# A change to a kernel

A Trainium2 kernel in raw Bass. Each change is traced through the code before it is run; then its result is given, and at the end why.

## The inputs

From the reference program:

~~~python
D_MODEL = 1024
BATCH = 1
SEQ = 512
DEPTH = 1
D_A = D_MODEL
CONV_A_WIDTH = 3
D_R = (D_MODEL * 5) // 4
N_RG_BLOCKS = 10
RG_BLOCK = D_R // N_RG_BLOCKS
CONV_R_WIDTH = 4
RG_C = 8.0
SPLITS = (D_A, 2 * D_A, 3 * D_A, 3 * D_A + D_R, 3 * D_A + 2 * D_R, 3 * D_A + 2 * D_R + D_MODEL)
D_IN = 3 * D_A + 2 * D_R + 2 * D_MODEL
N_EXPERTS = 16
N_GROUPS = 4
EXPERTS_PER_GROUP = N_EXPERTS // N_GROUPS
TOP_K = 2
D_FF_EXPERT = D_MODEL // 2
DN_ALPHA = (2.0 * DEPTH) ** 0.25
DN_BETA = (8.0 * DEPTH) ** -0.25
LN_EPS = 1e-5
kernel_name = 'hybrid_conv_rglru_grouped_moe_deepnorm'
_drawn_inputs = setup_inputs
def setup_inputs(seed: int = 0) -> dict:
    key = jax.random.key(seed)
    ks = jax.random.split(key, 24)
    def nrm(k, shape, scale):
        return jax.random.normal(k, shape, jnp.float32) * scale
    u = jax.random.uniform(ks[10], (DEPTH, D_R), jnp.float32, minval=0.9, maxval=0.999)
    p = u ** (1.0 / RG_C)
    rg_lambda = jnp.log(p) - jnp.log1p(-p)
    return {
        'x': nrm(ks[0], (BATCH, SEQ, D_MODEL), 1.0),
        'w_in': nrm(ks[1], (DEPTH, D_MODEL, D_IN), D_MODEL ** -0.5),
        'conv_a_w': nrm(ks[2], (DEPTH, CONV_A_WIDTH, D_A), CONV_A_WIDTH ** -0.5),
        'w_branch_a': nrm(ks[3], (DEPTH, D_A, D_MODEL), DN_BETA * D_A ** -0.5),
        'conv_r_w': nrm(ks[4], (DEPTH, CONV_R_WIDTH, D_R), CONV_R_WIDTH ** -0.5),
        'conv_r_b': nrm(ks[5], (DEPTH, D_R), 0.01),
        'w_rg_a': nrm(ks[6], (DEPTH, N_RG_BLOCKS, RG_BLOCK, RG_BLOCK), RG_BLOCK ** -0.5),
        'b_rg_a': nrm(ks[7], (DEPTH, N_RG_BLOCKS, RG_BLOCK), 0.01),
        'w_rg_x': nrm(ks[8], (DEPTH, N_RG_BLOCKS, RG_BLOCK, RG_BLOCK), RG_BLOCK ** -0.5),
        'b_rg_x': nrm(ks[9], (DEPTH, N_RG_BLOCKS, RG_BLOCK), 0.01),
        'rg_lambda': rg_lambda,
        'w_branch_r': nrm(ks[11], (DEPTH, D_R, D_MODEL), DN_BETA * D_R ** -0.5),
        'w_out': nrm(ks[12], (DEPTH, D_MODEL, D_MODEL), DN_BETA * D_MODEL ** -0.5),
        'ln1_g': 1.0 + nrm(ks[13], (DEPTH, D_MODEL), 0.02),
        'ln1_b': nrm(ks[14], (DEPTH, D_MODEL), 0.02),
        'w_router': nrm(ks[15], (D_MODEL, N_EXPERTS), D_MODEL ** -0.5),
        'b_router': nrm(ks[16], (N_EXPERTS,), 0.01),
        'w_exp_gate': nrm(ks[17], (DEPTH, N_EXPERTS, D_MODEL, D_FF_EXPERT), D_MODEL ** -0.5),
        'w_exp_up': nrm(ks[18], (DEPTH, N_EXPERTS, D_MODEL, D_FF_EXPERT), D_MODEL ** -0.5),
        'w_exp_down': nrm(ks[19], (DEPTH, N_EXPERTS, D_FF_EXPERT, D_MODEL), DN_BETA * D_FF_EXPERT ** -0.5),
        'ln2_g': 1.0 + nrm(ks[20], (DEPTH, D_MODEL), 0.02),
        'ln2_b': nrm(ks[21], (DEPTH, D_MODEL), 0.02),
    }
def setup_inputs(seed=0):
    import zlib
    import numpy as np
    out = dict(_drawn_inputs(seed))
    spreads = {}
    factors = {'b_rg_a': 84.043, 'b_rg_x': 32.393, 'ln2_g': 25.722, 'ln2_b': 23.947, 'conv_r_b': 2.717}
    for name, (base, spread) in spreads.items():
        noise = np.random.default_rng([zlib.crc32(name.encode()), seed]).standard_normal(out[name].shape)
        drawn = base * np.exp(spread * noise) if base else spread * noise
        out[name] = __import__('jax').numpy.asarray(drawn.astype(out[name].dtype))
    for name, factor in factors.items():
        out[name] = (out[name] * factor).astype(out[name].dtype)
    return out
~~~

## The kernel

This version passes the check below. Parts that the changes do not touch are left out, as marked.

~~~python
from contextlib import ExitStack
import concourse.bass as bass
from concourse import mybir
P = 128
F32 = mybir.dt.float32
F32R = mybir.dt.float32r
BF16 = mybir.dt.bfloat16
I32 = mybir.dt.int32
U32 = mybir.dt.uint32
ACT = mybir.ActivationFunctionType
ALU = mybir.AluOpType
AX = mybir.AxisListType.X
# ... lines 13 to 19 left out
        self.eng, self.sem, self.n = eng, sem, 0
    def link(self, ins):
        ins.then_inc(self.sem, 1)
        self.n = self.n + 1
        self.eng.wait_ge(self.sem, self.n)
# ... lines 25 to 30 left out
def trunk_moe(nc, x, w_in, conv_a_w, w_branch_a, conv_r_w, conv_r_b, w_rg_a, b_rg_a, w_rg_x, b_rg_x,
              rg_lambda, w_branch_r, w_out, ln1_g, ln1_b, w_router, b_router,
              w_exp_gate, w_exp_up, w_exp_down, ln2_g, ln2_b, out):
    _, S, D = x.shape
    DR = conv_r_b.shape[1]
    NE, DF = w_exp_gate.shape[1], w_exp_gate.shape[3]
    GRP = 4
    NG = NE // GRP
    KD, KR, KF = D // P, DR // P, DF // P
    TT = S // P
    ALPHA = 2.0 ** 0.25
    BLOCKS = NE + (2 * S - 1) // (P + 1)
    ROWS = 2 * S
    assert (S, D, DR, NE, DF) == (512, 1024, 1280, 16, 512)
    COL_H, COL_B, COL_C = 0, D, 2 * D
# ... lines 46 to 55 left out
    HALVES = 2
    SH = S // HALVES
    CHUNKS = HALVES * KD // 2
# ... lines 59 to 64 left out
    x1d = nc.dram_tensor("x1d", (ROWS + P, D), F32, kind="Internal").ap()
    ys = nc.dram_tensor("ys", (ROWS + P, D), F32, kind="Internal").ap()
    tab = nc.dram_tensor("tab", (BLOCKS * P, 2), I32, kind="Internal").ap()
    with ExitStack() as ctx:
        base = (nc.sbuf_base + 31) // 32 * 32
        def at(name, kib, shape, dt=F32):
            return nc.alloc_sbuf_tensor_at(name, shape, dt, offset=base + int(kib * KIB))
        def sem(name):
            return ctx.enter_context(nc.semaphore(name))
# ... lines 74 to 86 left out
        rows = at("rows", 102, [P, P])
# ... lines 88 to 100 left out
        x1 = at("x1", 186, [P, TT, D])
        ident = at("ident", 202, [P, P])
        before = at("before", 202.5, [P, P])
        ones = at("ones", 203, [P, P])
        chan = at("chan", 203.5, [P, P])
        wr = at("wr", 204, [P, KD, NE])
        decay = at("decay", 204.5, [P, 8, KR])
        brow = at("brow", 204.875, [P, NE])
        iota_e = at("iota_e", 204.9375, [P, NE])
# ... lines 110 to 113 left out
        slots = at("slots", 206.25, [P, P], BF16)
# ... lines 115 to 117 left out
        plan = at("plan", 205.25, [P, 8], I32)
        pick0 = at("pick0", 204.84375, [P, 4], U32)
        cur = at("cur", 205.28125, [P, 2], I32)
        keys = at("keys", 205.3125, [P, 3, TT])
        tokid = at("tokid", 205.375, [P, TT, 2], BF16)
# ... lines 123 to 128 left out
        chosen = at("chosen", 155.75, [P, 2, TT, NE])
# ... lines 130 to 160 stand in the diff
        small_landed = sem("small_landed")
        masks = sem("masks")
# ... lines 163 to 208 left out
        o_l = sem("o_l")
        o_done = sem("o_done")
        ln1_landed = sem("ln1_landed")
# ... lines 212 to 217 stand in the diff
        logit_done = sem("logit_done")
# ... lines 219 to 223 left out
        plan_done = sem("plan_done")
# ... lines 225 to 231 stand in the diff
        scat = sem("scat")
# ... lines 233 to 240 left out
        d_lo = sem("d_lo")
# ... lines 242 to 247 stand in the diff
        silu_done = sem("silu_done")
# ... lines 249 to 260 left out
        C_CA = lambda k, j: k * KD + j
# ... lines 262 to 268 stand in the diff
                if s < 4:
                    sp.wait_ge(gu_lo, b * 4 + (s - 3))
                else:
                    sp.wait_ge(d_lo, b * 2 + (s - 5))
            if expert is not None:
                sp.wait_ge(gu_lo, 4 * NE)
            e = b if expert is None else expert
            w = (w_exp_gate, w_exp_up, w_exp_down)[s // 2]
            w = w[0, e] if isinstance(e, int) else w[0, ds(e, 1)].rearrange("a k n -> (a k) n")
            if s < 4:
                src = w.rearrange("(k p) n -> p k n", p=P)[:, 4 * (s % 2):4 * (s % 2) + 4, :]
            else:
                src = w.rearrange("(k p) n -> p k n", p=P)[:, :, (s - 4) * DF:(s - 3) * DF]
            sp.dma_start(est[s][:], src).then_inc(e_landed[s], 16)
        @block.sync
        def _(sp):
# ... lines 285 to 309 left out
            for src, n in ((conv_a_w[0].rearrange("k (j c) -> (k j) c", c=P), 3 * KD),
# ... lines 311 to 317 stand in the diff
            load_rg(1, 1)
            sp.dma_start(wr[:], w_router.rearrange("(k p) e -> p k e", p=P)).then_inc(small_landed, 16)
            sp.dma_start(brow[:], b_router.rearrange("(a e) -> a e", a=1).to_broadcast([P, NE])
                         ).then_inc(small_landed, 16)
# ... lines 322 to 351 left out
            for s in range(2):
                load_expert(sp, 0, s)
# ... lines 354 to 372 stand in the diff
            with sp.Fori(3, NE) as b:
# ... lines 374 to 399 left out
        def _(pool):
# ... lines 401 to 419 left out
            nc.gpsimd.iota(tokid[:, :, 1], pattern=[[P, TT]], base=0, channel_multiplier=0,
                           allow_small_or_imprecise_dtypes=True).then_inc(masks, 1)
            nc.gpsimd.iota(vacant[:, :, 0], pattern=[[1, P]], base=ROWS,
                           channel_multiplier=0).then_inc(masks, 1)
            nc.gpsimd.memset(vacant[:, :, 1], 0).then_inc(masks, 1)
            pool.wait_ge(masks, 10)
            pool.wait_ge(tile_done, 20)
            pool.dma_start(tab.rearrange("(b p) w -> b p w", p=P), vacant[0:BLOCKS]).then_inc(tab_cleared, 16)
            pool.dma_start(x1d[ROWS:ROWS + P, :], zero[:]).then_inc(trash_zeroed, 16)
            pool.wait_ge(tab_cleared, 16)
            pool.wait_ge(trash_zeroed, 16)
            def gather(b, idx):
                pool.indirect_dma_start(out=xe[b % 2][:], out_offset=None, in_=x1d,
                                        in_offset=bass.IndirectOffsetOnAxis(ap=idx, axis=0),
                                        bounds_check=ROWS - 1, oob_is_err=False).then_inc(xe_landed[b % 2], 16)
            def scatter(b, idx):
                pool.wait_ge(y_evac, b * 2 + 2)
# ... lines 437 to 459 stand in the diff
                if b >= 4:
# ... lines 461 to 463 left out
            pool.wait_ge(plan_done, 2)
# ... lines 465 to 481 left out
        def _(pe):
# ... lines 483 to 508 left out
            pe.wait_ge(xt_lo, 2)
# ... lines 510 to 516 stand in the diff
                for k in range(K):
# ... lines 518 to 521 left out
                    mm = pe.matmul(bank, s_lo[:, k, :], m_hi[:, k, :], start=False, stop=(k == K - 1))
# ... lines 523 to 563 left out
            for N0, bank, moving, read, K in (
# ... lines 565 to 569 left out
                if N0 == N_GA:
# ... lines 571 to 576 stand in the diff
                n = KR if N0 == N_YR else KD
# ... lines 578 to 581 left out
                with pe.Fori(1, n // 2) as i:
# ... lines 583 to 589 stand in the diff
                for k in range(KD):
                    if t == 0:
                        if h == 0:
# ... lines 593 to 642 stand in the diff
                for q in range(t):
# ... lines 644 to 646 left out
            for q in range(TT):
                mm = pe.matmul(psB[1][:, TT * NE:(TT + 1) * NE], ones_b[:], sel[:, q, :],
                               start=(q == 0), stop=(q == TT - 1))
            mm.then_inc(pos_done, 1)
            def rows_t(b, p, landed, count):
                pe.wait_ge(landed, count)
                if not (isinstance(b, int) and b == 0):
                    pe.wait_ge(xe_l, b)
                for k in range(KD):
# ... lines 656 to 672 stand in the diff
                pe.wait_ge(h_done, b + 1)
                if not first:
                    pe.wait_ge(h_l, b)
                for k in range(KF):
                    mm = pe.transpose(psC[1][:, 0, k * P:(k + 1) * P], hb[:, k * P:(k + 1) * P], ident[:])
                mm.then_inc(h_t, 1)
            def down(b, first=False):
                pe.wait_ge(h_l, b + 1)
                for s in range(2):
# ... lines 682 to 684 left out
                    for k in range(KF):
                        pe.matmul(psB[s], hT_hi[:, k, :], ehi[4 + s][:, k, :], start=(k == 0), stop=False)
                        pe.matmul(psB[s], hT_hi[:, k, :], elo[4 + s][:, k, :], start=False, stop=False)
# ... lines 688 to 708 stand in the diff
                gate_up(b)
                rows_t(b + 1, p, landed, count)
                down(b - 1)
# ... lines 712 to 718 stand in the diff
            hidden_t(NE - 1)
            down(NE - 1)
            pe.wait_ge(plan_done, 2)
# ... lines 722 to 742 left out
        def _(act):
# ... lines 744 to 805 left out
            with act.Fori(0, KD // 2) as i:
                for q in range(2):
                    j, m = 2 * i + q, 3 * q
                    N = lambda n: (6 * i + (N_A + m + n), 3 * i + (N_A + m + n) // 2)
# ... lines 810 to 878 left out
            def e_round(b, s, first=False):
                act.wait_ge(e_landed[s], b * 16 + 16)
                if not first:
                    if s < 4:
                        act.wait_ge(gu_used, b * 4 + (s - 3))
                    else:
# ... lines 885 to 893 stand in the diff
# ... lines 894 to 897 left out
            e_round(0, 1, first=True)
# ... lines 899 to 924 stand in the diff
                    act.wait_ge(h_done, b)
                A(sg[:], psA[0], ACT.Silu).then_inc(silu_done, 1)
            def hidden_round(b, first=False):
                act.wait_ge(h_t, b + 1)
                if not first:
                    act.wait_ge(d_used, b * 2)
                A(hT_hi[:], psC[1][:, 0, :].rearrange("p (k c) -> p k c", c=P), ACT.Copy).then_inc(h_h, 1)
            def y_out(b, s):
                act.wait_ge(d_used, b * 2 + (s + 1))
                if b < 2:
                    act.wait_ge(lists_landed, 16)
                else:
# ... lines 937 to 957 stand in the diff
            y_out(NE - 2, 0)
# ... lines 959 to 983 left out
        def _(dve):
# ... lines 985 to 1066 left out
            def gated_conv(i):
                for q in range(2):
                    j, m = 2 * i + q, 3 * q
                    N = 6 * i + (N_A + m)
# ... lines 1071 to 1089 left out
            def branch_a(i):
                for p in range(2):
                    lo(2 * i + (N_BA + p + 2), p)
                    if p == 0:
                        dve.wait_ge(sq_done, i + 1)
                        q = ds(i * QC, QC)
                        chain.link(V.scalar_tensor_tensor(tf[:, q], zf[:, q], 1.0, tf[:, q], ALU.add, ALU.mult))
# ... lines 1097 to 1102 stand in the diff
                    chain.link(V.tensor_tensor_scan(_tile(zbuf, j), _tile(zbuf, j), _tile(ibuf, j), 0.0,
# ... lines 1104 to 1126 left out
            def gr(i, last):
                for p in range(2):
                    lo(2 * i + (N_GR + p + 2), p, K=KR if last else KD)
# ... lines 1130 to 1135 stand in the diff
                h, q = c // (KD // 2), c % (KD // 2)
                dve.wait_ge(o_h, c + 1)
                V.tensor_tensor(o_lo[h][:, 2 * q:2 * q + 2, :], o_st[c % 3][:], o_hi[h][:, 2 * q:2 * q + 2, :],
                                ALU.subtract).then_inc(o_l, 1)
# ... lines 1140 to 1150 left out
            def e_rest(b, s):
                if s < 4:
                    dve.wait_ge(gu_hi, b * 4 + (s + 1))
                else:
                    dve.wait_ge(d_hi, b * 2 + (s - 3))
                V.tensor_tensor(elo[s][:], est[s][:], ehi[s][:], ALU.subtract).then_inc(gu_lo if s < 4 else d_lo, 1)
# ... lines 1157 to 1163 stand in the diff
                chain.link(V.bn_aggr(st1[:, t, 12:14], st1[:, t, 0:12].rearrange("p (a c) -> p a c", c=6)))
                V.tensor_scalar(st1[:, t, 14:15], st1[:, t, 13:14], LN_EPS, 0.25, ALU.add, ALU.mult).then_inc(var_done, 1)
                dve.wait_ge(std_done, t + 1)
                chain.link(V.reciprocal(st1[:, t, 16:17], st1[:, t, 15:16]))
# ... lines 1168 to 1177 stand in the diff
            def variance(u, n, count, eps=LN_EPS):
                dve.wait_ge(stats_done, count)
                for v in range(u, u + n):
                    ins = V.bn_aggr(stat[:, 24 + 2 * v:26 + 2 * v],
                                    stat[:, 12 * v:12 * v + 12].rearrange("p (a c) -> p a c", c=6))
                chain.link(ins)
                for v in range(u, u + n):
                    ins = V.tensor_scalar(stat[:, 28 + v:29 + v], stat[:, 25 + 2 * v:26 + 2 * v], eps, 0.25,
# ... lines 1186 to 1211 left out
            dve.wait_ge(ln1_landed, 32)
# ... lines 1213 to 1220 stand in the diff
                chain.link(V.tensor_tensor(o, a, b, op))
            def red(o, a, op):
                chain.link(V.tensor_reduce(o, a, AX, op))
            ex, iota3 = r16[1], iota_e[:].unsqueeze(1).to_broadcast([P, TT, NE])
            lb, inside = r16[2], r16[4]
            def beats(o, v):
                o = o[:].rearrange("p g (a b) -> p g a b", b=4)
                for d, mine, other in ((1, o[:, :, 0:3, 0], o[:, :, 0:3, 3]),
# ... lines 1229 to 1231 left out
                    ins = V.tensor_tensor(other, v[:, :, d:4], v[:, :, 0:4 - d], ALU.is_gt)
# ... lines 1233 to 1241 stand in the diff
            red(r16[3][:].rearrange("p t e -> p (t e)"), won_e[:].rearrange("p g (e c) -> p (g e) c", c=3), ALU.add)
# ... lines 1243 to 1251 left out
            dve.wait_ge(sel_done, 1)
# ... lines 1253 to 1258 stand in the diff
            at_pos = psB[1][:, 0:TT * NE].rearrange("p (t e) -> p t e", e=NE)
# ... lines 1260 to 1281 stand in the diff
            chain.link(V.tensor_tensor_scan(inc, ones[:, 0:NE], ext, 0.0, ALU.mult, ALU.add))
# ... lines 1283 to 1290 left out
            V.tensor_reduce(rowsum[:, 0, :], row[:], AX, ALU.max)
# ... lines 1292 to 1297 stand in the diff
            tt(paid[0][:], r16[8][:], r16[3][:], ALU.mult)
# ... lines 1299 to 1303 left out
            dve.wait_ge(masks, 6)
            for n in range(2):
# ... lines 1306 to 1319 stand in the diff
                V.tensor_tensor(xe_lo[:], psC[0][:].rearrange("p a (k c) -> p (a k) c", c=P), xe_hi[:],
                                ALU.subtract).then_inc(xe_l, 1)
            def hidden(b, first=False):
                dve.wait_ge(silu_done, b + 1)
                dve.wait_ge(gu_used, b * 4 + 4)
                if not first:
                    dve.wait_ge(h_t, b)
                V.tensor_tensor(hb[:], sg[:], psA[1], ALU.mult).then_inc(h_done, 1)
            def hidden_rest(b):
# ... lines 1329 to 1351 stand in the diff
            hidden_rest(NE - 1)
            e_rest(NE - 1, 5)
            dve.wait_ge(plan_done, 2)
# ... lines 1355 to 1408 left out
~~~

## The check

Each version is built for the chip and then run in the instruction-level simulator with its race detector on. The run must end, and the outputs must be finite and agree with the reference within bounds. A version can fail by a data race, a semaphore race, a deadlock, NaN or inf, wrong values, a read of memory that it has not written, or a refusal by the build. The simulator fills memory that was never written with NaN and refuses most reads of bytes that still belong to an earlier tile.

## Change 1, to the kernel above

~~~diff
--- before.py
+++ after.py
@@ -130,31 +130,37 @@
         rowsum = at("rowsum", 161.75, [P, 2, TT])
         x1T = at("x1T", 170, [P, TT, KD, P])
         ln1_gb = [at("ln1_g", 92, [P, D]), at("ln1_b", 72, [P, D])]
+        wr_b = at("wr_b", 202.5, [P, KD, NE])
+        folded = at("folded", 207.3125, [P, 2, NE])
+        shift = at("shift", 207.4375, [P, TT, NE])
         o_st = [at(f"o_st{p}", 174 + 4 * p, [P, 2, S]) for p in range(3)]
         o_hi = [at(f"o_hi{h}", o, [P, KD, S], F32R) for h, o in enumerate([76, 106])]
         o_lo = [at(f"o_lo{h}", o, [P, KD, S], F32R) for h, o in enumerate([0, 122])]
         st1 = at("st1", 207, [P, TT, 20])
-        est = [at(f"est{s}", o, [P, 4, DF]) for s, o in enumerate([16, 24, 0, 8, 32, 40])]
-        ehi = [at(f"ehi{s}", o, [P, 4, DF], F32R) for s, o in enumerate([48, 64, 76, 106, 122, 170])]
-        elo = [at(f"elo{s}", o, [P, 4, DF], F32R) for s, o in enumerate([56, 96, 84, 114, 130, 178])]
+        est = [at(f"est{s}", o, [P, 4, DF]) for s, o in enumerate([16, 24, 32, 40, 106, 114])]
+        ehi = [at(f"ehi{s}", o, [P, 4, DF], F32R) for s, o in enumerate([48, 64, 76, 0, 122, 170])]
+        elo = [at(f"elo{s}", o, [P, 4, DF], F32R) for s, o in enumerate([56, 96, 84, 8, 130, 178])]
         xe = [at("xe0", 138, [P, D]), at("xe1", 92, [P, D])]
         xe_hi = at("xe_hi", 142, [P, KD, P], F32R)
         xe_lo = at("xe_lo", 146, [P, KD, P], F32R)
+        xe1_hi = at("xe1_hi", 162, [P, KD, P], F32R)
+        xe1_lo = at("xe1_lo", 166, [P, KD, P], F32R)
         sg = at("sg", 150, [P, DF])
         hb = at("hb", 152, [P, DF])
         hT_hi = at("hT_hi", 154, [P, KF, P], F32R)
         hT_lo = at("hT_lo", 156, [P, KF, P], F32R)
         yb = [at("yb0", 158, [P, D]), at("yb1", 72, [P, D])]
         ln2_gb = at("ln2_gb", 162, [P, 2, D])
-        chosen_by = at("chosen_by", 151, [P, 3, TT, P], BF16)
+        chosen_by = at("chosen_by", 152, [P, 2, TT, P], BF16)
+        first_by = at("first_by", 150, [P, TT, P])
         yg = at("yg", 0, [P, 2, TT, D])
         pairs = [ctx.enter_context(nc.psum_tensor(f"ps{n}", [P, 2, S], F32)) for n in "CDAB"]
         psC = pairs[0:2]
         psA, psB = ([pair[:, i, :] for i in range(2)] for pair in pairs[2:4])
         ps6 = [psC[0][:, 0, :], psC[0][:, 1, :], psC[1][:, 0, :], psC[1][:, 1, :], psB[0], psB[1]]
-        pick_ps = [psA[0], psA[1], psC[1][:, 0, :]]
+        logit_ps = [psB[0][:, t * NE:(t + 1) * NE] for t in range(TT - 1)] + [psB[1][:, 0:NE]]
+        pick_ps = [None, psC[1][:, 0, :], psC[1][:, 1, :]]
         out_ps = [pairs[3], pairs[0], pairs[1], pairs[2]]
-        back_ps = [pairs[0], pairs[1], pairs[0], pairs[1]]
         x_landed = [sem(f"x_landed{t}") for t in range(TT)]
         sp_step = sem("sp_step")
         rows_landed = sem("rows_landed")
@@ -212,6 +218,10 @@
         stats_done = sem("stats_done")
         var_done = sem("var_done")
         std_done = sem("std_done")
+        r_done = sem("r_done")
+        x1_half = sem("x1_half")
+        folding = sem("folding")
+        fold_t = sem("fold_t")
         x1_done = sem("x1_done")
         x1_t = sem("x1_t")
         x1T_done = sem("x1T_done")
@@ -225,7 +235,9 @@
         trash_zeroed = sem("trash_zeroed")
         tab_cleared = sem("tab_cleared")
         x1_stored = sem("x1_stored")
+        x1_again = sem("x1_again")
         key_done = sem("key_done")
+        first_done = sem("first_done")
         by_done = sem("by_done")
         pick_t = sem("pick_t")
         pick_done = sem("pick_done")
@@ -242,6 +254,9 @@
         d_used = sem("d_used")
         xe_landed = [sem(f"xe_landed{p}") for p in range(2)]
         more_landed = sem("more_landed")
+        x0_t = sem("x0_t")
+        x0_h = sem("x0_h")
+        x0_l = sem("x0_l")
         xe_t = sem("xe_t")
         xe_h = sem("xe_h")
         xe_l = sem("xe_l")
@@ -262,7 +277,9 @@
         C_CR = lambda k, j: 3 * KD + k * KR + j
         C_CB = 3 * KD + 4 * KR
         C_BA, C_BX, C_LAM = C_CB + KR, C_CB + 2 * KR, C_CB + 3 * KR
-        NROW = C_LAM + KR
+        C_G = C_LAM + KR
+        C_BN = C_G + KD
+        NROW = C_BN + KD
         block = ctx.enter_context(nc.Block())
         def load_expert(sp, b, s, expert=None, again=False):
             if again or b > 0:
@@ -311,7 +328,9 @@
                            (conv_r_w[0].rearrange("k (j c) -> (k j) c", c=P), 4 * KR),
                            (conv_r_b[0].rearrange("(j c) -> j c", c=P), KR),
                            (b_rg_a[0], KR), (b_rg_x[0], KR),
-                           (rg_lambda[0].rearrange("(j c) -> j c", c=P), KR)):
+                           (rg_lambda[0].rearrange("(j c) -> j c", c=P), KR),
+                           (ln1_g[0].rearrange("(j c) -> j c", c=P), KD),
+                           (ln1_b[0].rearrange("(j c) -> j c", c=P), KD)):
                 sp.dma_start(rows[r:r + n, :], src).then_inc(rows_landed, 16)
                 r += n
             load_rg(0, 0)
@@ -354,19 +373,23 @@
             for q, v in enumerate((ln1_g, ln1_b)):
                 sp.dma_start(ln1_gb[q][:], v.to_broadcast([P, D])).then_inc(ln1_landed, 16)
             load_out(7)
-            for s in (4, 5):
-                load_expert(sp, 0, s)
-            sp.wait_ge(o_done, TT)
             for s in (2, 3):
                 load_expert(sp, 0, s)
             for s in range(2):
                 load_expert(sp, 1, s)
-            for t in range(TT):
+            for t in range(TT - 1):
                 sp.wait_ge(x1_done, t + 1)
                 sp.dma_start(x1d[t * P:(t + 1) * P, :], x1[:, t, :]).then_inc(x1_stored, 16)
+            sp.wait_ge(o_done, HALVES * TT)
+            for s in (4, 5):
+                load_expert(sp, 0, s)
+            sp.wait_ge(x1_done, TT)
+            sp.dma_start(x1d[S - P:S, :], x1[:, TT - 1, :]).then_inc(x1_stored, 16)
+            for s in range(2, 4):
+                load_expert(sp, 1, s)
             for t in range(TT):
-                sp.dma_start(x1d[S + t * P:S + (t + 1) * P, :], x1[:, t, :]).then_inc(x1_stored, 16)
-            for s in range(2, 6):
+                sp.dma_start(x1d[S + t * P:S + (t + 1) * P, :], x1[:, t, :]).then_inc(x1_again, 16)
+            for s in range(4, 6):
                 load_expert(sp, 1, s)
             for s in range(4):
                 load_expert(sp, 2, s)
@@ -437,23 +460,20 @@
                 pool.indirect_dma_start(out=ys, out_offset=bass.IndirectOffsetOnAxis(ap=idx, axis=0),
                                         in_=yb[b % 2][:], in_offset=None, bounds_check=ROWS - 1,
                                         oob_is_err=False).then_inc(y_stored[b % 2] if b < NE - 1 else more_stored, 16)
-            pool.wait_ge(x1_stored, 32 * TT)
-            pool.wait_ge(pick_done, 1)
-            gather(0, pick0[:, 0:1])
-            pool.wait_ge(pick_done, 2)
-            gather(1, pick0[:, 1:2])
+            pool.wait_ge(x1_stored, 16 * TT)
+            for e in (1, 2):
+                pool.wait_ge(pick_done, e)
+                gather(e, pick0[:, e:e + 1])
             pool.wait_ge(dest_done, 1)
             for n in range(2):
                 for t in range(TT):
                     pool.indirect_dma_start(
                         out=tab, out_offset=bass.IndirectOffsetOnAxis(ap=dest[:, n, t:t + 1], axis=0),
                         in_=pick[:, n, t, :], in_offset=None).then_inc(scat, 16)
-            pool.wait_ge(xe_t, 1)
-            pool.wait_ge(pick_done, 3)
-            gather(2, pick0[:, 2:3])
             pool.wait_ge(scat, 16 * 2 * TT)
             pool.dma_start(lists[:], tab.rearrange("(b p) w -> p b w", p=P)).then_inc(lists_landed, 16)
             pool.wait_ge(lists_landed, 16)
+            pool.wait_ge(x1_again, 16 * TT)
             for b in range(3, NE):
                 pool.wait_ge(xe_t, b - 1)
                 gather(b, lists[:, b, 0:1].bitcast(U32))
@@ -510,7 +530,7 @@
             first_half(range(2))
             x_back(3)
             first_half(range(2, KD))
-            pe.wait_ge(rows_landed, 16 * 6)
+            pe.wait_ge(rows_landed, 16 * 8)
             pe.transpose(psB[0][:, 0:NROW], rows[0:NROW, :], ident[0:NROW, 0:NROW]).then_inc(chan_t, 1)
             def product(bank, stat, moving, K, ready=None):
                 (s_hi, s_lo), (m_hi, m_lo) = stat, moving
@@ -571,6 +591,12 @@
                     pe.wait_ge(ya_done, KD)
                 if N0 == N_GR:
                     pe.wait_ge(hg_done, KR)
+                    pe.wait_ge(folding, 1)
+                    for n in range(2):
+                        for k in range(KD):
+                            mm = pe.matmul(psC[0][:, 0, n * NE:(n + 1) * NE], ones[:], (wr, wr_b)[n][:, k, :],
+                                           start=(k == 0), stop=(k == KD - 1))
+                    mm.then_inc(fold_t, 1)
                 if N0 == N_BR:
                     pe.wait_ge(ga_read, KD)
                     pe.wait_ge(hg_l, KR)
@@ -583,7 +609,7 @@
                     for p in range(2):
                         pe.wait_ge(read, 2 * i + (p - 1))
                         tile(2 * i + (N0 + p), p, bank[p], moving, K)
-            def out_tile(h, t):
+            def out_tile(h, t, between=None):
                 if t == TT - 1:
                     pe.wait_ge(mf_done, KD)
                 cols = slice(t * P, (t + 1) * P)
@@ -593,50 +619,55 @@
                             pe.wait_ge(mg_l, k + 1)
                         if k % 2 == 0:
                             pe.wait_ge(o_l, h * KD // 2 + k // 2 + 1)
+                    if between is not None and k == KD // 2:
+                        between()
                     pe.matmul(out_ps[t][:, h, :], mg_hi[:, k, cols], o_hi[h][:, k, :], start=(k == 0), stop=False)
                     pe.matmul(out_ps[t][:, h, :], mg_lo[:, k, cols], o_hi[h][:, k, :], start=False, stop=False)
                     mm = pe.matmul(out_ps[t][:, h, :], mg_hi[:, k, cols], o_lo[h][:, k, :], start=False,
                                    stop=(k == KD - 1))
                 mm.then_inc(o_done, 1)
-            def x1_back(t):
-                pe.wait_ge(x1_done, t + 1)
-                if t < 2:
-                    pe.wait_ge(stats_done, TT + t + 2)
-                else:
-                    pe.wait_ge(x1T_done, t - 1)
-                for k in range(KD):
-                    mm = pe.transpose(back_ps[t][:, k // 4, (k % 4) * P:(k % 4 + 1) * P],
+            def r_back(t, h):
+                pe.wait_ge(r_done, h * TT + t + 1)
+                for k in range(4 * h, 4 * h + 4):
+                    mm = pe.transpose(out_ps[t][:, h, (k % 4) * P:(k % 4 + 1) * P],
                                       x1[:, t, k * P:(k + 1) * P], ident[:])
-                mm.then_inc(x1_t, 1)
+                return mm
+            def rows_back(t):
+                r_back(t, 0)
+                r_back(t, 1).then_inc(x1_t, 1)
             def warm(n, bank=psB[1]):
                 for _ in range(n):
                     pe.matmul(bank, ehi[0][:, 0, 0:P], ehi[0][:, 0, :], start=True, stop=True)
+            def router_part(t, ks):
+                for k in ks:
+                    mm = pe.matmul(logit_ps[t], x1T[:, t, k, :], wr[:, k, :],
+                                   start=(k == 0), stop=(k == KD - 1))
+                return mm
             def router(t):
                 pe.wait_ge(x1T_done, t + 1)
-                for k in range(KD):
-                    mm = pe.matmul(psB[0][:, t * NE:(t + 1) * NE], x1T[:, t, k, :], wr[:, k, :],
-                                   start=(k == 0), stop=(k == KD - 1))
-                mm.then_inc(logit_done, 1)
+                router_part(t, range(KD)).then_inc(logit_done, 1)
+            def between_2():
+                rows_back(1)
+                router(0)
+            def between_3():
+                rows_back(2)
+                r_back(3, 0).then_inc(x1_t, 1)
             pe.wait_ge(gr_read, KD)
-            pe.wait_ge(small_landed, 32)
             for t in range(TT):
                 out_tile(0, t)
-            for t in range(TT - 1):
-                out_tile(1, t)
-            x1_back(0)
-            out_tile(1, TT - 1)
+            out_tile(1, 0)
+            out_tile(1, 1, lambda: rows_back(0))
+            out_tile(1, 2, between_2)
+            out_tile(1, 3, between_3)
+            router(1)
+            router(2)
+            r_back(3, 1).then_inc(x1_t, 1)
+            pe.wait_ge(x1T_done, TT)
+            router_part(3, range(0, 4))
+            pe.wait_ge(x1T_done, TT + 1)
+            router_part(3, range(4, KD)).then_inc(logit_done, 1)
             pe.wait_ge(gu_hi, 1)
-            x1_back(1)
-            x1_back(2)
-            router(0)
-            router(1)
-            warm(3)
-            router(2)
-            warm(2)
-            x1_back(3)
-            warm(4)
-            router(3)
-            warm(9)
+            warm(14, psC[1][:, 1, :])
             pe.wait_ge(sel_done, 1)
             pe.wait_ge(masks, 8)
             for t in range(TT):
@@ -656,17 +687,21 @@
                     mm = pe.transpose(psC[0][:, k // 4, (k % 4) * P:(k % 4 + 1) * P],
                                       xe[p][:, k * P:(k + 1) * P], ident[:])
                 mm.then_inc(xe_t, 1)
-            def gate_up(b, first=False):
-                pe.wait_ge(xe_l, b + 1)
-                for s in range(4):
+            def gate_up(b, first=False, parts=range(4), rows=None):
+                x_hi, x_lo = rows or (xe_hi, xe_lo)
+                if not first:
+                    pe.wait_ge(xe_l, b + 1)
+                for s in parts:
+                    if first and s < 2:
+                        pe.wait_ge((x0_l, xe_l)[s], 1)
                     if s % 2 == 0 and not first:
                         pe.wait_ge((silu_done, h_done)[s // 2], b)
                     pe.wait_ge(gu_lo, b * 4 + (s + 1))
                     for k in range(4):
                         q = 4 * (s % 2) + k
-                        pe.matmul(psA[s // 2], xe_hi[:, q, :], ehi[s][:, k, :], start=(q == 0), stop=False)
-                        pe.matmul(psA[s // 2], xe_hi[:, q, :], elo[s][:, k, :], start=False, stop=False)
-                        mm = pe.matmul(psA[s // 2], xe_lo[:, q, :], ehi[s][:, k, :], start=False,
+                        pe.matmul(psA[s // 2], x_hi[:, q, :], ehi[s][:, k, :], start=(q == 0), stop=False)
+                        pe.matmul(psA[s // 2], x_hi[:, q, :], elo[s][:, k, :], start=False, stop=False)
+                        mm = pe.matmul(psA[s // 2], x_lo[:, q, :], ehi[s][:, k, :], start=False,
                                        stop=(q == KD - 1))
                     mm.then_inc(gu_used, 1)
             def hidden_t(b, first=False):
@@ -688,21 +723,37 @@
                         mm = pe.matmul(psB[s], hT_lo[:, k, :], ehi[4 + s][:, k, :], start=False,
                                        stop=(k == KF - 1))
                     mm.then_inc(d_used, 1)
-            warm(4, psB[0])
-            for e in range(3):
-                pe.wait_ge(by_done, e + 1)
+            def picks(e):
+                for q in range(TT):
+                    mm = pe.matmul(pick_ps[e][:, 0:2], chosen_by[:, e - 1, q, :], tokid[:, q, :],
+                                   start=(q == 0), stop=(q == TT - 1))
+                mm.then_inc(pick_t, 1)
+            warm(6, psB[0])
+            pe.wait_ge(x1_done, TT - 1)
+            pe.wait_ge(x1_half, 1)
+            for k in range(KD):
+                if k == 4:
+                    pe.wait_ge(x1_done, TT)
                 for t in range(TT):
-                    mm = pe.matmul(pick_ps[e][:, 0:2], chosen_by[:, e, t, :], tokid[:, t, :],
-                                   start=(t == 0), stop=(t == TT - 1))
-                mm.then_inc(pick_t, 1)
-            warm(14, psB[0])
-            rows_t(0, 0, xe_landed[0], 16)
-            warm(9, psB[0])
-            gate_up(0, first=True)
+                    if k == 0:
+                        pe.wait_ge(first_done, t + 1)
+                    mm = pe.matmul(psC[0][:, k // 4, (k % 4) * P:(k % 4 + 1) * P], x1[:, t, k * P:(k + 1) * P],
+                                   first_by[:, t, :], start=(t == 0), stop=(t == TT - 1))
+                if k == 3:
+                    mm.then_inc(x0_t, 1)
+                    pe.wait_ge(by_done, 1)
+                    picks(1)
+            mm.then_inc(xe_t, 1)
+            gate_up(0, first=True, parts=range(1))
+            pe.wait_ge(by_done, 2)
+            picks(2)
+            gate_up(0, first=True, parts=range(1, 2))
             rows_t(1, 1, xe_landed[1], 16)
+            gate_up(0, first=True, parts=range(2, 4))
+            gate_up(1, parts=range(2), rows=(xe1_hi, xe1_lo))
             hidden_t(0, first=True)
-            gate_up(1)
-            rows_t(2, 0, xe_landed[0], 32)
+            gate_up(1, parts=range(2, 4), rows=(xe1_hi, xe1_lo))
+            rows_t(2, 0, xe_landed[0], 16)
             down(0, first=True)
             hidden_t(1)
             def turn(b, p, landed, count):
@@ -712,7 +763,7 @@
                 hidden_t(b)
             with pe.Fori(1, NE // 2 - 1) as i:
                 turn(2 * i, 1, xe_landed[1], i * 16 + 16)
-                turn(2 * i + 1, 0, xe_landed[0], i * 16 + 32)
+                turn(2 * i + 1, 0, xe_landed[0], i * 16 + 16)
             turn(NE - 2, 1, xe_landed[1], NE // 2 * 16)
             gate_up(NE - 1)
             down(NE - 2)
@@ -885,9 +936,10 @@
                         act.wait_ge(d_used, b * 2 + (s - 5))
                 A(ehi[s][:], est[s][:], ACT.Copy).then_inc(gu_hi if s < 4 else d_hi, 1)
             act.wait_ge(mg_l, KD)
-            def x1_copy(t):
-                act.wait_ge(x1_t, t + 1)
-                A(x1T[:, t], back_ps[t][:].rearrange("p a (k c) -> p (a k) c", c=P), ACT.Copy).then_inc(x1T_done, 1)
+            def rT_copy(t, halves=(0, 1)):
+                lo, n = 4 * halves[0], 4 * len(halves)
+                A(x1T[:, t, lo:lo + n], out_ps[t][:, halves[0]:halves[-1] + 1, :].rearrange("p a (k c) -> p (a k) c", c=P),
+                  ACT.Copy).then_inc(x1T_done, 1)
             def std(t):
                 act.wait_ge(var_done, t + 1)
                 A(st1[:, t, 15:16], st1[:, t, 14:15], ACT.Sqrt).then_inc(std_done, 1)
@@ -899,26 +951,35 @@
             o_round(7)
             std(0)
             act.wait_ge(o_done, TT)
+            act.wait_ge(o_l, CHUNKS)
+            act.wait_ge(x1_t, 1)
+            rT_copy(0)
             e_round(0, 2, first=True)
             std(1)
-            act.wait_ge(o_l, CHUNKS)
-            x1_copy(0)
+            act.wait_ge(x1_t, 2)
+            rT_copy(1)
+            e_round(0, 3, first=True)
             std(2)
-            x1_copy(1)
+            act.wait_ge(x1_t, 3)
+            rT_copy(2)
+            act.wait_ge(x1_t, 4)
+            rT_copy(3, (0,))
+            act.wait_ge(x1_t, 5)
+            rT_copy(3, (1,))
             std(3)
-            x1_copy(2)
-            act.wait_ge(o_done, HALVES * TT)
-            e_round(0, 3, first=True)
-            x1_copy(3)
+            A(decay[:, 7, 0:1], ones[:, 0:1], ACT.Exp)
             act.wait_ge(lmax_done, 1)
             A(r16[1][:], r16[0][:], ACT.Exp).then_inc(exp_done, 1)
+            act.wait_ge(o_done, HALVES * TT)
             e_round(0, 4, first=True)
-            e_round(0, 5, first=True)
             def rows_round(b, first=False):
                 act.wait_ge(xe_t, b + 1)
                 if not first:
                     act.wait_ge(gu_used, b * 4)
                 A(xe_hi[:], psC[0][:].rearrange("p a (k c) -> p (a k) c", c=P), ACT.Copy).then_inc(xe_h, 1)
+            def rows_half(q):
+                A(xe_hi[:, 4 * q:4 * q + 4], psC[0][:, q, :].rearrange("p (k c) -> p k c", c=P), ACT.Copy
+                  ).then_inc((x0_h, xe_h)[q], 1)
             def silu(b, first=False):
                 act.wait_ge(gu_used, b * 4 + 2)
                 if not first:
@@ -937,21 +998,42 @@
                     act.wait_ge(y_stored[b % 2], b // 2 * 16)
                 A(yb[b % 2][:, s * DF:(s + 1) * DF], psB[s], ACT.Copy,
                   scale=lists[:, b, 1:2].bitcast(F32)).then_inc(y_evac, 1)
-            rows_round(0, first=True)
-            def turn(b, prev=True, first=False):
+            act.wait_ge(x0_t, 1)
+            rows_half(0)
+            act.wait_ge(xe_t, 1)
+            rows_half(1)
+            def turn(b):
                 e_round(b + 1, 0)
                 e_round(b + 1, 1)
-                silu(b, first)
+                silu(b)
                 rows_round(b + 1)
                 e_round(b + 1, 2)
                 e_round(b + 1, 3)
                 for s in range(2):
-                    if prev:
-                        e_round(b, 4 + s)
-                        y_out(b - 1, s)
-                hidden_round(b, first)
-            turn(0, prev=False, first=True)
-            for b in range(1, NE - 1):
+                    e_round(b, 4 + s)
+                    y_out(b - 1, s)
+                hidden_round(b)
+            e_round(1, 0)
+            e_round(1, 1)
+            act.wait_ge(xe_t, 2)
+            A(xe1_hi[:], psC[0][:].rearrange("p a (k c) -> p (a k) c", c=P), ACT.Copy).then_inc(xe_h, 1)
+            silu(0, first=True)
+            e_round(0, 5, first=True)
+            e_round(1, 2)
+            e_round(1, 3)
+            hidden_round(0, first=True)
+            e_round(2, 0)
+            e_round(2, 1)
+            silu(1)
+            act.wait_ge(xe_t, 3)
+            A(xe_hi[:], psC[0][:].rearrange("p a (k c) -> p (a k) c", c=P), ACT.Copy).then_inc(xe_h, 1)
+            e_round(2, 2)
+            e_round(2, 3)
+            for s in range(2):
+                e_round(1, 4 + s)
+                y_out(0, s)
+            hidden_round(1)
+            for b in range(2, NE - 1):
                 turn(b)
             silu(NE - 1)
             e_round(NE - 1, 4)
@@ -1097,6 +1179,12 @@
                         V.tensor_tensor(xf[:, q], xf[:, q], tf[:, q], ALU.mult).then_inc(bt_done, 1)
             chain.loop(KD // 2, branch_a, 1)
             dve.wait_ge(bt_done, 4)
+            dve.wait_ge(small_landed, 32)
+            dve.wait_ge(masks, 3)
+            for v, c0 in ((wr_b, C_BN), (wr, C_G)):
+                chain.link(V.tensor_tensor(v[:], wr[:],
+                                           chan[:, c0:c0 + KD].unsqueeze(2).to_broadcast([P, KD, NE]), ALU.mult))
+            dve.sem_inc(folding, 1)
             def gelu_r(i):
                 for p in range(2):
                     j = 2 * i + p
@@ -1130,6 +1218,9 @@
             with dve.Fori(0, KD // 2 - 1) as i:
                 gr(i, False)
             gr(KD // 2 - 1, True)
+            dve.wait_ge(fold_t, 1)
+            V.tensor_copy(folded[:, 0, :], psC[0][:, 0, 0:NE])
+            chain.link(V.tensor_tensor(folded[:, 1, :], psC[0][:, 0, NE:2 * NE], brow[:], ALU.add))
             dve.wait_ge(gr_read, KD)
             dve.wait_ge(m_done, KD)
             def o_rest(c):
@@ -1157,7 +1248,8 @@
             def residual(h, t):
                 row = x1[:, t, h * S:(h + 1) * S]
                 dve.wait_ge(o_done, h * TT + t + 1)
-                chain.link(V.scalar_tensor_tensor(row, row, ALPHA, out_ps[t][:, h, :], ALU.mult, ALU.add))
+                V.scalar_tensor_tensor(row, row, ALPHA, out_ps[t][:, h, :], ALU.mult, ALU.add).then_inc(r_done, 1)
+                dve.wait_ge(r_done, h * TT + t + 1)
                 V.bn_stats(st1[:, t, 6 * h:6 * h + 6], row).then_inc(stats_done, 1)
             def norm(t):
                 dve.wait_ge(stats_done, TT + t + 1)
@@ -1168,10 +1260,22 @@
                 chain.link(V.scalar_tensor_tensor(st1[:, t, 17:18], st1[:, t, 16:17], st1[:, t, 14:15], st1[:, t, 15:16],
                                                   ALU.mult, ALU.add))
                 chain.link(V.reciprocal(st1[:, t, 18:19], st1[:, t, 17:18]))
+                chain.link(V.tensor_tensor(st1[:, t, 19:20], st1[:, t, 12:13], st1[:, t, 18:19], ALU.mult))
+                chain.link(V.scalar_tensor_tensor(shift[:, t, :], folded[:, 0, :], st1[:, t, 19:20], folded[:, 1, :],
+                                                  ALU.mult, ALU.subtract))
+            def spread(t):
+                dve.wait_ge(x1_t, t + 1)
                 chain.link(V.scalar_tensor_tensor(x1[:, t, :], x1[:, t, :], st1[:, t, 12:13], ln1_gb[0][:],
                                                   ALU.subtract, ALU.mult))
                 V.scalar_tensor_tensor(x1[:, t, :], x1[:, t, :], st1[:, t, 18:19], ln1_gb[1][:],
                                        ALU.mult, ALU.add).then_inc(x1_done, 1)
+            def spread_half(t, h, done):
+                cols = slice(h * S, (h + 1) * S)
+                dve.wait_ge(x1_t, 5)
+                chain.link(V.scalar_tensor_tensor(x1[:, t, cols], x1[:, t, cols], st1[:, t, 12:13], ln1_gb[0][:, cols],
+                                                  ALU.subtract, ALU.mult))
+                V.scalar_tensor_tensor(x1[:, t, cols], x1[:, t, cols], st1[:, t, 18:19], ln1_gb[1][:, cols],
+                                       ALU.mult, ALU.add).then_inc(done, 1)
             def moments(halves, u):
                 for h, half in enumerate(halves):
                     V.bn_stats(stat[:, 12 * u + 6 * h:12 * u + 6 * h + 6], half).then_inc(stats_done, 1)
@@ -1213,8 +1317,8 @@
             for t in range(TT):
                 residual(1, t)
                 norm(t)
-            e_rest(0, 2)
-            dve.wait_ge(small_landed, 32)
+                if t < TT - 1:
+                    spread(t)
             def b16(v):
                 return v.unsqueeze(2).to_broadcast([P, TT, NE])
             def tt(o, a, b, op):
@@ -1233,9 +1337,11 @@
                 chain.link(ins)
             def fours(v):
                 return v[:].rearrange("p t (g e) -> p (t g) e", e=GRP)
-            dve.wait_ge(logit_done, TT)
-            tt(lb[:], psB[0][:, 0:TT * NE].rearrange("p (t e) -> p t e", e=NE),
-               brow[:].unsqueeze(1).to_broadcast([P, TT, NE]), ALU.add)
+            for t in range(TT):
+                dve.wait_ge(logit_done, max(t + 1, TT - 1))
+                ins = V.scalar_tensor_tensor(lb[:, t, :], logit_ps[t], st1[:, t, 18:19],
+                                             shift[:, t, :], ALU.mult, ALU.subtract)
+            chain.link(ins)
             red(r1[0][:], lb[:], ALU.max)
             V.tensor_tensor(r16[0][:], lb[:], b16(r1[0][:]), ALU.subtract).then_inc(lmax_done, 1)
             beats(won_e, fours(lb))
@@ -1253,6 +1359,7 @@
             for e in range(3):
                 ins = V.tensor_scalar(keys[:, e, :], sel[:, :, e], -1000.0, 1000.0, ALU.mult, ALU.add)
             chain.link(ins)
+            spread_half(TT - 1, 0, x1_half)
             dve.wait_ge(pos_done, 1)
             cnt, ext, inc, bb = (r16[n][:, 0, :] for n in (9, 10, 11, 12))
             pos, row = r16[13], r16[14]
@@ -1260,22 +1367,23 @@
             def listed(e):
                 dve.wait_ge(key_done, e + 1)
                 for t in range(TT):
-                    ins = V.tensor_scalar(chosen_by[:, e, t, :], slots[:], keys[:, e, t:t + 1], None, ALU.is_equal)
+                    ins = V.tensor_scalar(chosen_by[:, e - 1, t, :], slots[:], keys[:, e, t:t + 1], None, ALU.is_equal)
                 ins.then_inc(by_done, 1)
             def picked(e):
-                dve.wait_ge(pick_t, e + 1)
+                dve.wait_ge(pick_t, e)
                 V.tensor_scalar(pick0[:, e:e + 1], pick_ps[e][:, 0:1], pick_ps[e][:, 1:2],
                                 None, ALU.add).then_inc(pick_done, 1)
             for e in range(3):
                 V.tensor_tensor(keys[:, e, :], keys[:, e, :], at_pos[:, :, e], ALU.add).then_inc(key_done, 1)
-            listed(0)
+            dve.wait_ge(key_done, 1)
+            for t in range(TT):
+                V.tensor_scalar(first_by[:, t, :], slots[:], keys[:, 0, t:t + 1], None, ALU.is_equal
+                                ).then_inc(first_done, 1)
+            spread_half(TT - 1, 1, x1_done)
             listed(1)
-            picked(0)
             listed(2)
             V.tensor_copy(pos[:], at_pos)
             chain.link(V.tensor_copy(cnt, psB[1][:, TT * NE:(TT + 1) * NE]))
-            picked(1)
-            picked(2)
             chain.link(V.tensor_scalar(ext, cnt, float(P), None, ALU.is_gt))
             for n in range(2, TT):
                 chain.link(V.scalar_tensor_tensor(ext, cnt, float(n * P), ext, ALU.is_gt, ALU.add))
@@ -1292,6 +1400,14 @@
             red(r1[1][:], row[:], ALU.add)
             chain.link(V.tensor_tensor(rowsum[:, 1, :], r1[1][:], rowsum[:, 0, :], ALU.subtract))
             chain.link(V.tensor_scalar(dest[:], rowsum[:], -1.0, None, ALU.add))
+            for e in (1, 2):
+                picked(e)
+            def rows_half(q):
+                dve.wait_ge((x0_h, xe_h)[q], 1)
+                V.tensor_tensor(xe_lo[:, 4 * q:4 * q + 4], psC[0][:, q, :].rearrange("p (k c) -> p k c", c=P),
+                                xe_hi[:, 4 * q:4 * q + 4], ALU.subtract).then_inc((x0_l, xe_l)[q], 1)
+            rows_half(0)
+            rows_half(1)
             paid = [r16[6], r16[7]]
             tt(r16[8][:], ex[:], sel[:], ALU.mult)
             tt(r16[3][:], row[:], b16(rowsum[:, 0, :]), ALU.is_equal)
@@ -1306,14 +1422,7 @@
                 ins = V.scalar_tensor_tensor(pick[:, n, :, 1].bitcast(F32), r1[5 + n][:], 1.0 / ALPHA, r1[8][:],
                                              ALU.mult, ALU.mult)
             ins.then_inc(dest_done, 1)
-            more_n = BLOCKS - NE
-            below, owner = chosen[:].rearrange("p a t e -> p (a t) e")[:, 0:more_n], rowsum[:].rearrange("p a t -> p (a t)")[:, 0:more_n]
-            tt(below, inc.unsqueeze(1).to_broadcast([P, more_n, NE]),
-               iota_e[:, 0:more_n].unsqueeze(2).to_broadcast([P, more_n, NE]), ALU.is_le)
-            red(owner, below, ALU.add)
-            chain.link(V.tensor_scalar(owner, owner, float(NE - 1), None, ALU.min))
-            chain.link(V.tensor_copy(plan[:, 0:more_n], owner))
-            V.tensor_copy(plan[:, 7:8], inc[:, NE - 1:NE]).then_inc(plan_done, 2)
+            e_rest(0, 2)
             e_rest(0, 3)
             def rows_rest(b):
                 dve.wait_ge(xe_h, b + 1)
@@ -1329,23 +1438,45 @@
                 dve.wait_ge(h_h, b + 1)
                 V.tensor_tensor(hT_lo[:], psC[1][:, 0, :].rearrange("p (k c) -> p k c", c=P), hT_hi[:],
                                 ALU.subtract).then_inc(h_l, 1)
-            rows_rest(0)
-            def turn(b, prev=True, first=False):
+            def turn(b):
                 e_rest(b + 1, 0)
                 e_rest(b + 1, 1)
-                if first:
-                    e_rest(b, 4)
-                    e_rest(b, 5)
-                hidden(b, first)
+                hidden(b)
                 rows_rest(b + 1)
                 e_rest(b + 1, 2)
                 e_rest(b + 1, 3)
-                if prev:
-                    e_rest(b, 4)
-                    e_rest(b, 5)
+                e_rest(b, 4)
+                e_rest(b, 5)
                 hidden_rest(b)
-            turn(0, prev=False, first=True)
-            with dve.Fori(1, NE - 1) as b:
+            e_rest(1, 0)
+            dve.wait_ge(xe_h, 2)
+            V.tensor_tensor(xe1_lo[:], psC[0][:].rearrange("p a (k c) -> p (a k) c", c=P), xe1_hi[:],
+                            ALU.subtract).then_inc(xe_l, 1)
+            e_rest(1, 1)
+            hidden(0, first=True)
+            e_rest(0, 4)
+            e_rest(1, 2)
+            e_rest(1, 3)
+            hidden_rest(0)
+            e_rest(0, 5)
+            more_n = BLOCKS - NE
+            below, owner = chosen[:].rearrange("p a t e -> p (a t) e")[:, 0:more_n], rowsum[:].rearrange("p a t -> p (a t)")[:, 0:more_n]
+            tt(below, inc.unsqueeze(1).to_broadcast([P, more_n, NE]),
+               iota_e[:, 0:more_n].unsqueeze(2).to_broadcast([P, more_n, NE]), ALU.is_le)
+            red(owner, below, ALU.add)
+            chain.link(V.tensor_scalar(owner, owner, float(NE - 1), None, ALU.min))
+            chain.link(V.tensor_copy(plan[:, 0:more_n], owner))
+            V.tensor_copy(plan[:, 7:8], inc[:, NE - 1:NE]).then_inc(plan_done, 2)
+            e_rest(2, 0)
+            e_rest(2, 1)
+            hidden(1)
+            rows_rest(2)
+            e_rest(2, 2)
+            e_rest(2, 3)
+            e_rest(1, 4)
+            e_rest(1, 5)
+            hidden_rest(1)
+            with dve.Fori(2, NE - 1) as b:
                 turn(b)
             hidden(NE - 1)
             e_rest(NE - 1, 4)
~~~

### Trace

1. The diff, in order.
- Layout: adds `wr_b` (202.5), `folded` (207.3125), `shift` (207.4375), `xe1_hi`/`xe1_lo` (162, 166) and `first_by` (150). It moves est, ehi, elo and `chosen_by`. `pick_ps` becomes psC[1], and `logit_ps` is new on psB.
- Semaphores: `r_done`, `x1_half`, `folding`, `fold_t`, `x1_again`, `first_done`, `x0_t/h/l`.
- `NROW` grows by two KD groups, with two more row DMAs.
- SP: reordered loads and stores. Pool: `gather(0)` is gone, `gather(2)` is earlier, and there is an `x1_again` wait.
- PE: fold matmuls, transposes of the unnormalised rows, expert 0's rows picked by matmul, split `gate_up`.
- ACT: `rT_copy`, `rows_half`, hand-unrolled rounds 0 and 1.
- DVE: folding, `spread`, logits from `shift`, `first_by`, and the `more_n` plan block moved from before `e_rest(0, 3)` to after `e_rest(0, 5)`.

2. Rows. C_CB = 24+40 = 64, C_BA = 74, C_BX = 84, C_LAM = 94, C_G = 104, C_BN = 112, so NROW = 120, which fits 128 partitions. Eight DMAs give 128, matching `rows_landed, 16 * 8`. The count agrees.

3. Does the router algebra hold? With `wr` scaled by g, the logit is rstd*(r·gw) - mean*rstd*sum(gw) + sum(bw) + brow. `st1[...,19:20]` is mean*rstd. `shift` is folded0*that - folded1, and `lb` subtracts `shift`. The signs agree. `wr_b` is formed first from raw `wr`, and each product is linked.

4. `wr_b` takes 512 bytes, exactly the bytes of `before`. DVE waits `masks, 3` first. The last reader of `before` is in left-out lines, so this stays unjudged. `shift` ends at 207.6875 KiB; the exact base and neighbours are not all printed.

5. Could the fold result in psC[0] bank 0 be overwritten before DVE reads it? `out_tile(0, 1)` writes that bank, and `gr_read` alone would not order it. But `out_tile(0, 0)` waits `o_l` at 1 and above, and `o_rest` is defined after the linked `folded[:, 1, :]` instruction. That wait closes it. Which banks the GR tiles use is left out.

6. Moved expert buffers. est[4..5] at 106-122 cover o_hi[1]; SP waits `o_done, HALVES * TT`. ehi[2] at 76 and ehi[3] at 0 cover o_hi[0] and o_lo[0]; ACT waits `o_done, TT`. ehi[4] at 122 covers o_lo[1]; ACT waits for all 8 `o_done`. x1T at 170-186 covers o_st at 174-186; `act.wait_ge(o_l, CHUNKS)` precedes `rT_copy(0)`. ehi[5] at 170 covers x1T slots 0-1; `e_round(0, 5)` follows `silu(0)`, whose `gu_used` 2 comes after every router matmul on PE. These hold.

7. Row gathers. xe0 receives gathers 2, 4, ..., 14. `rows_t(2)` waits 16, the trip i=1 row 4 waits 32, and i=6 row 14 waits 112, which is seven gathers. xe1 receives 1, 3, ..., 15, and row 15 waits 128. `gather(3)` waits `xe_t` 2, reached by `rows_t(1)`. xe1 lies on ln1_g, but Pool's `x1_stored, 16 * TT` includes the last store, which is behind `x1_done, TT`. The counts agree.

8. Is there a cycle around `e_rest(0, 2)`? It now follows both `rows_half` calls, which need ACT's copies and PE's picked rows. PE reaches `x0_t` and `xe_t` from `first_done`, `x1_half`, `x1_done`, `by_done`, all issued earlier on DVE. `gate_up(0)` parts 0 and 1 need only `gu_lo` 1 and 2. SP's `load_expert(sp, 1, 2)` waits `gu_lo` 3, and nothing DVE needs before `e_rest(0, 2)` is queued behind it: the last store on `x1_stored` precedes it. No cycle appears.

9. `first_by` (150-152) lies on `sg`, and `chosen_by` (152-154) on `hb`. ACT writes `sg` after `gu_used` 2, which PE raises after the row picking and `picks(2)`. `hb` is written after `gu_used` 4. Both overlaps are ordered.

10. The moved plan block. `chosen` is `at("chosen", 155.75, [P, 2, TT, NE])`: 2*4*16*4 = 512 bytes, spanning 155.75-156.25. `hT_hi` is at 154 with 4*128*4 = 2048 bytes, spanning 154-156. `hT_lo` spans 156-158. BLOCKS = 16 + 1023//129 = 23, so `more_n` is 7, and `below` writes 7*16*4 = 448 bytes, 155.75-156.1875. That covers `hT_hi[:, 3, 64:128]` and the first 48 elements of `hT_lo[:, 0]`.

11. Is `hT` live then? DVE's order is `hidden_rest(0)`, which raises `h_l` to 1, then `e_rest(0, 5)`, then `tt(below, ...)`. ACT's `hidden_round(0)` has already filled `hT_hi`. The reader is PE's `down(0, first=True)`: `pe.wait_ge(h_l, b + 1)`, then matmuls with `hT_hi[:, k, :]` and `hT_lo[:, k, :]`. It comes after gate_up(1) parts 2-3 and `rows_t(2)`.

12. Does anything make DVE wait for `down(0)` before the write? Between `hidden_rest(0)` and `tt(below, ...)` stands only `e_rest(0, 5)`, which waits `d_hi` 2 from ACT's `e_round(0, 5, first=True)`. With `first=True` that round waits only `e_landed[5]`. No `d_used` wait stands there, and `chain.link` waits on DVE's own completions. Conversely, `down(0)` waits on nothing that the plan block increments. The second half of `down(0)` consumes `elo[5]`, the product of the instruction just in front of the write, so at least that half cannot precede the plan block by any guaranteed order. The write and the reads are unordered.

13. In the old order the block preceded `e_rest(0, 3)`, hence `gate_up(0)` part 3, `hidden(0)` and the fill of `hT_hi`, so `chosen` was dead before `hT` came alive. That protection went with the move. The Trainium skill's big picture says that engines run in parallel and that unsynchronised access to the same memory is a real hazard.

14. A second conflict in the same block: `owner` is `rowsum` at 161.75, inside yb0 (158-162). ACT's `y_out(0, 1)` writes columns 512-1023 of yb0 after `d_used` 2 and `lists_landed`. No wait on that path names the plan block; of the SP loads that ACT's rounds need, load (2,2) waits `gu_lo` 7, already past. The placement of `inc` (r16[11]) is left out. This stays secondary.

15. Weighing. Earlier handoffs close on printed waits, apart from the unseen uses in steps 4 and 5. The plan block's write to `chosen` over `hT_hi`/`hT_lo` is unordered with the `down(0)` reads on every schedule. If the write lands first, expert 0's down product is also damaged, but the unordered access itself is met first. The forecast is a data race in SBUF between DVE's `below` write and PE's `down(0)`.

Verdict before the run: it fails with a data race (chance of passing: 5 in 100).

### Result

The version deadlocked.

~~~text
DeadlockException: Deadlock detected!
simulate(): machine quiescent with 17 timeline(s) still parked — deadlock:
  core 0 I-2523: parked on SemWait { wait: SyncWait { sync_type: semaphore, id: 209, ant_name: Some("x0_l"), wait_mode: sem_ge_imm, wait_value: Some(1), wait_reg: None }, receive_overhead_ns: 12 }
  core 0 I-3947: parked on SemWait { wait: SyncWait { sync_type: semaphore, id: 200, ant_name: Some("gu_used"), wait_mode: sem_ge_imm, wait_value: Some(1), wait_reg: None }, receive_overhead_ns: 8 }
  core 0 I-531: parked on SemWait { wait: SyncWait { sync_type: semaphore, id: 199, ant_name: Some("gu_lo"), wait_mode: sem_ge_imm, wait_value: Some(3), wait_reg: None }, receive_overhead_ns: 0 }
  core 0 I-5366: parked on SemWait { wait: SyncWait { sync_type: semaphore, id: 186, ant_name: Some("pick_t"), wait_mode: sem_ge_imm, wait_value: Some(2), wait_reg: None }, receive_overhead_ns: 7 }
[cut]
~~~

## Trying a fix

The printed lines, before the message is cut, show `x0_l` parked at 1 and `pick_t` parked at 2. DVE runs `picked(1)` and `picked(2)` before `rows_half(0)`, the only producer of `x0_l` 1. PE runs `gate_up(0, first=True, parts=range(1))`, which waits for `x0_l` 1, before `picks(2)`, which raises `pick_t` to 2. Each waits for the other; the parked `gu_used` 1 and `gu_lo` 3 follow. The change's DVE loop `for e in (1, 2):` and its PE order, with `picks(2)` behind part 0 of `gate_up(0)`, together set this off. `rows_half(0)` must precede `picked(2)`; this keeps PE's overlap, which moving `picks(2)` would give up. The deadlock hid the fault of steps 10 to 13: `below` overwrites `hT_hi` and `hT_lo`. The plan block must precede `hidden(0, first=True)`, on which the fill of `hT_hi` depends.

~~~diff
--- before.py
+++ after.py
@@ -1401,6 +1401,5 @@
             chain.link(V.tensor_tensor(rowsum[:, 1, :], r1[1][:], rowsum[:, 0, :], ALU.subtract))
             chain.link(V.tensor_scalar(dest[:], rowsum[:], -1.0, None, ALU.add))
-            for e in (1, 2):
-                picked(e)
+            picked(1)
             def rows_half(q):
                 dve.wait_ge((x0_h, xe_h)[q], 1)
@@ -1408,4 +1407,5 @@
                                 xe_hi[:, 4 * q:4 * q + 4], ALU.subtract).then_inc((x0_l, xe_l)[q], 1)
             rows_half(0)
+            picked(2)
             rows_half(1)
             paid = [r16[6], r16[7]]
@@ -1454,10 +1454,4 @@
                             ALU.subtract).then_inc(xe_l, 1)
             e_rest(1, 1)
-            hidden(0, first=True)
-            e_rest(0, 4)
-            e_rest(1, 2)
-            e_rest(1, 3)
-            hidden_rest(0)
-            e_rest(0, 5)
             more_n = BLOCKS - NE
             below, owner = chosen[:].rearrange("p a t e -> p (a t) e")[:, 0:more_n], rowsum[:].rearrange("p a t -> p (a t)")[:, 0:more_n]
@@ -1468,4 +1462,10 @@
             chain.link(V.tensor_copy(plan[:, 0:more_n], owner))
             V.tensor_copy(plan[:, 7:8], inc[:, NE - 1:NE]).then_inc(plan_done, 2)
+            hidden(0, first=True)
+            e_rest(0, 4)
+            e_rest(1, 2)
+            e_rest(1, 3)
+            hidden_rest(0)
+            e_rest(0, 5)
             e_rest(2, 0)
             e_rest(2, 1)
~~~

`rows_half(0)` needs only `x0_h`, which ACT raises after `x0_t`, so PE can pass part 0 and reach `picks(2)`. No semaphore count changes. The linked `below` write now precedes `h_done` 1, hence `h_t` and every `hT` write. The plan block waits on DVE's own completions only, so it adds no cycle. The placement of `r16` and the last users of `before` are unseen; another race hidden by the deadlock is the main risk, but passing is more likely. Chance of passing: 70 in 100.

The patched version passed the check.

The run confirms that both edits together pass; the move of the plan block was not tested alone, and the patched version was not run on a chip. The patch cures the cycle and orders `below` ahead of the `hT` fill. It gives up the later place of the plan block, which now stands ahead of `hidden(0, first=True)`. Moving `picks(2)` in front of part 0 on PE would also break the cycle. A DVE wait for `d_used` 2 in front of the plan block's later place would keep `below` off the reads of `down(0)`, but it would leave the `rowsum` conflict of step 14, so it is no cure by itself.

## Why change 1 failed

The deciding rule is in the code: each block's waits hold its queue in program order, and each missing increment stood behind the other wait. Before the change all picks preceded `gate_up(0)` on PE, so no pick waited on a product. A chip would hang too: the Trainium skill's page on debugging hangs names unsatisfiable semaphore waits as a cause.

For the second fault the rule is that where two tensors share bytes and different engines use them, the last use of one must be ordered ahead of the first write of the other, by a wait or a chain of waits. The plan block's old place in front of `e_rest(0, 3)` supplied that order, through the waits that lead from there to the fill of `hT_hi`. No run showed this fault by itself; it rests on the offsets and waits.

The trace in hindsight. Step 8 is wrong. It says "`gate_up(0)` parts 0 and 1 need only `gu_lo` 1 and 2", but the printed function also waits for `x0_l` and `xe_l` at 1. It asked only about `e_rest(0, 2)` and never placed `picked(2)` before `rows_half(0)`.

Step 15 ranked an access that this version never reaches, and its claim that the earlier handoffs close on printed waits is false for `pick_t` and `x0_l`. The overlap in steps 10 to 13 stands on the code, but no run met it by itself. The patched version lacks it, and step 14's `rowsum` conflict too, because the plan block now precedes `hidden(0, first=True)`.

Step 7 checked gather counts but not range. `gather(1)` and `gather(2)` name all of `x1d` while SP may still write rows from `S` up under `x1_again`. The patched version leaves this as it was and passed, so the check did not object.

To carry over. When a producer's work is split and interleaved with other work on one engine, as `picks(1)`, `gate_up` part 0, `picks(2)` are here, write the waits and increments of every engine in the handoff side by side, and check that no wait stands ahead of an increment on which, through the other engines, its own release depends.
